# A change to a kernel

A Trainium2 kernel in Tile. Each change is traced through the code before it is run; then its result is given, and at the end why.

## The inputs

From the reference program:

~~~python
D_MODEL = 1024
BATCH = 1
SEQ = 256
DEPTH = 1
GRID_W = 64
CTX_LEN = 256
HEAD_DIM = 64
A_HEADS = 8
A_KV_HEADS = 2
A_GROUP = A_HEADS // A_KV_HEADS
WINDOW = 128
BLOCK = 128
A_SCALE = HEAD_DIM ** -0.5
MLA_HEADS = 8
MLA_NOPE = 64
MLA_ROPE = 32
MLA_V = 64
MLA_Q_LORA = 384
MLA_KV_LORA = 256
MLA_SCALE = (MLA_NOPE + MLA_ROPE) ** -0.5
A_Q_W = A_HEADS * HEAD_DIM
A_KV_W = A_KV_HEADS * HEAD_DIM
PROJ_SPLITS = (A_Q_W, A_Q_W + A_KV_W, A_Q_W + 2 * A_KV_W, A_Q_W + 2 * A_KV_W + MLA_Q_LORA,
               A_Q_W + 2 * A_KV_W + MLA_Q_LORA + MLA_KV_LORA)
PROJ_WIDTH = A_Q_W + 2 * A_KV_W + MLA_Q_LORA + MLA_KV_LORA + MLA_ROPE
MIX_WIDTH = A_HEADS * HEAD_DIM + MLA_HEADS * MLA_V
N_EXPERTS = 32
TOP_K = 4
D_FF = 1024
SWIGLU_LIMIT = 7.0
SWIGLU_ALPHA = 1.702
MOE_BLOCK = 256
ROPE_BASE = 10000.0
EPS = 1e-6
NEG_INF = -1e30
kernel_name = 'hybrid_swa_mla_moe_dit_layer'
_drawn_inputs = setup_inputs
def setup_inputs(seed: int = 0) -> dict:
    key = jax.random.key(seed)
    ks = jax.random.split(key, 24)
    f32 = jnp.float32
    L, D = DEPTH, D_MODEL
    def nrm(k, shape, scale):
        return jax.random.normal(k, shape, f32) * scale
    return {
        'x': nrm(ks[0], (BATCH, SEQ, D), 1.0),
        'c': nrm(ks[1], (BATCH, D), 1.0),
        'ctx': nrm(ks[2], (BATCH, CTX_LEN, D), 1.0),
        'c_ctx': nrm(ks[3], (D,), 1.0),
        'w_ada': nrm(ks[4], (L, D, 6 * D), 0.5 * D ** -0.5),
        'b_ada': nrm(ks[5], (L, 6 * D), 0.02),
        'g_mix_pre': 1.0 + nrm(ks[6], (L, D), 0.1),
        'g_mix_post': 1.0 + nrm(ks[7], (L, D), 0.1),
        'w_in': nrm(ks[8], (L, D, PROJ_WIDTH), D ** -0.5),
        'sink': nrm(ks[9], (L, A_HEADS), 1.0),
        'g_q_a': 1.0 + nrm(ks[10], (L, MLA_Q_LORA), 0.1),
        'w_uq': nrm(ks[11], (L, MLA_Q_LORA, MLA_HEADS * (MLA_NOPE + MLA_ROPE)), MLA_Q_LORA ** -0.5),
        'g_kv_a': 1.0 + nrm(ks[12], (L, MLA_KV_LORA), 0.1),
        'w_ukv': nrm(ks[13], (L, MLA_KV_LORA, MLA_HEADS * (MLA_NOPE + MLA_V)), MLA_KV_LORA ** -0.5),
        'w_o': nrm(ks[14], (L, MIX_WIDTH, D), MIX_WIDTH ** -0.5),
        'g_ffn_pre': 1.0 + nrm(ks[15], (L, D), 0.1),
        'g_ffn_post': 1.0 + nrm(ks[16], (L, D), 0.1),
        'w_router': nrm(ks[17], (L, D, N_EXPERTS), D ** -0.5),
        'b_router': nrm(ks[18], (L, N_EXPERTS), 0.01),
        'w_gate_up': nrm(ks[19], (L, N_EXPERTS, D, 2 * D_FF), D ** -0.5),
        'b_gate_up': nrm(ks[20], (L, N_EXPERTS, 2 * D_FF), 0.02),
        'w_down': nrm(ks[21], (L, N_EXPERTS, D_FF, D), D_FF ** -0.5),
        'b_down': nrm(ks[22], (L, N_EXPERTS, D), 0.02),
    }
def setup_inputs(seed=0):
    import zlib
    import numpy as np
    out = dict(_drawn_inputs(seed))
    spreads = {}
    factors = {'sink': 8.0, 'b_gate_up': 8.0, 'b_down': 8.0, 'g_q_a': 3.477, 'b_router': 4.927}
    for name, (base, spread) in spreads.items():
        noise = np.random.default_rng([zlib.crc32(name.encode()), seed]).standard_normal(out[name].shape)
        drawn = base * np.exp(spread * noise) if base else spread * noise
        out[name] = jnp.asarray(drawn.astype(out[name].dtype))
    for name, factor in factors.items():
        out[name] = (out[name] * factor).astype(out[name].dtype)
    return out
~~~

## The kernel

This version passes the check below. Parts that the changes do not touch are left out, as marked.

~~~python
from contextlib import ExitStack
import concourse.bass as bass
import concourse.tile as tile
from concourse import mybir
from concourse._compat import with_exitstack
F32 = mybir.dt.float32
F32R = mybir.dt.float32r
BF16 = mybir.dt.bfloat16
I32 = mybir.dt.int32
U32 = mybir.dt.uint32
AF = mybir.ActivationFunctionType
ALU = mybir.AluOpType
AX = mybir.AxisListType
PSUM = bass.MemoryType.PSUM
SP = mybir.EngineType.SP
P = 128
D = 1024
KD = D // P
T = 256
NT = T // P
E = 32
TOPK = 4
FF = 1024
CAP = 64
SLOTS = 12
# ... lines 26 to 32 stand in the diff
ALPHA = 1.702
A_SCALE = 64 ** -0.5
B_SCALE = 96 ** -0.5
NEG = -1e30
HEADS_A = [0, 4, 1, 5, 2, 6, 3, 7]
C_ID = 0
C_FOLD = C_ID + P
C_M0 = C_FOLD + CAP
# ... lines 41 to 46 left out
C_EV = C_THR + 1
C_ONE = C_EV + 1
C_END = C_ONE + P
R_CA, R_SA, R_CB, R_SB = 0, 64, 128, 160
R_SINK = 192
R_BR = 200
R_END = 232
G_ADA, G_MPRE, G_QA, G_KVA, G_FPRE, G_SINK = 0, 48, 56, 59, 61, 69
# ... lines 55 to 61 left out
def layer_kernel(ctx, tc, x, cx, cc, wadr, bada, grows, win0, winB, winC, winD, wuqa, wuqb, wukv, wo, wr, wexp, bgu, bgx, bdn, cols, rows, consts, out):
    nc = tc.nc
    V, S, G, PE = nc.vector, nc.scalar, nc.gpsimd, nc.tensor
    cst = ctx.enter_context(tc.tile_pool(name="cst", bufs=1))
    ring = ctx.enter_context(tc.tile_pool(name="ring", bufs=R1))
# ... lines 67 to 69 left out
        return ring.tile([P, 2048], F32, name="slot", tag="slot")
    def wide():
        return ring.tile([P, 2048], F32, name="slot", tag="wide", bufs=2)
# ... lines 73 to 78 left out
    con = cst.tile([P, C_END], F32, name="con")
# ... lines 80 to 87 left out
    nc.sync.dma_start(con, consts)
    ident = con[:, C_ID:C_ID + P]
    fold = con[:, C_FOLD:C_FOLD + CAP]
    iota = con[:, C_IOTA:C_IOTA + P]
    mh = cst.tile([P, 8], F32, name="mh")
    G.memset(mh, -0.5)
    ident_b = cst.tile([P, P], BF16, name="ident_b")
    V.tensor_copy(ident_b, ident)
    tri_b = cst.tile([P, P], BF16, name="tri_b")
    V.tensor_copy(tri_b, con[:, C_TRI:C_TRI + P])
    ones_b = cst.tile([P, P], BF16, name="ones_b")
    V.memset(ones_b, 1.0)
    def rsqrt_mean(ss, n, r2=None):
        r = sm.tile([P, 1], F32, name="rstd", bufs=4)
        V.tensor_scalar(r, ss, 1.0 / n, EPS, op0=ALU.mult, op1=ALU.add)
        if r2 is None:
            r2 = sm.tile([P, 1], F32, name="rstd2", bufs=4)
        G.tensor_tensor(r2, r, mh[:, 0:1], op=ALU.pow)
        return r2
    flip = [0]
    def evac(o, i):
# ... lines 109 to 111 left out
        else:
            S.copy(o, i)
    def split(hi, lo, src, late=False, eng=V):
        a = S.copy(hi, src)
        b = eng.tensor_tensor(lo, src, hi.bitcast(F32), op=ALU.subtract)
# ... lines 117 to 119 left out
    def mm3(o, lhs, rhs, start, stop):
        lh, ll = lhs
        rh, rl = rhs
        PE.matmul(o, lh, rh, start=start, stop=False, skip_group_check=True)
        PE.matmul(o, lh, rl, start=False, stop=False, skip_group_check=True)
        PE.matmul(o, ll, rh, start=False, stop=stop, skip_group_check=True)
# ... lines 126 to 129 left out
    pqa = stA.enter_context(tc.tile_pool(name="pqa", bufs=1))
    stB = ExitStack()
    pq = stB.enter_context(tc.tile_pool(name="pq", bufs=1))
# ... lines 133 to 136 left out
    stQ = ExitStack()
    psb = stQ.enter_context(tc.tile_pool(name="psb", bufs=1, space=PSUM))
    def pmm(shape=(P, 512)):
        return ps.tile(list(shape), F32, name="mm", tag="mm", bufs=4)
    def ptp(shape=(P, 4, P)):
# ... lines 142 to 149 stand in the diff
    wrs = pqa.tile([P, KD, E], F32, name="wrs")
    accs = [pqa.tile([P, D], F32, name=f"accw{i}") for i in range(3)] + [vpost]
    ct = [pqa.tile([P, D], F32, name="ct", tag="ct", bufs=2) for t in range(NT)]
    cqT = pq.tile([P, NT, 3, P], F32, name="cqT", tag="cqT")
    vg = pq.tile([P, 4, 2, 64], F32, name="vg")
    krt = pq.tile([P, 4, 32], F32, name="krt")
    ex = sm.tile([P, KD, 2], F32, name="ex", bufs=1)
    S.activation(ex, ccs, AF.Exp, scale=-1.0)
    V.tensor_scalar(ex, ex, 1.0, None, op0=ALU.add)
    V.reciprocal(ex, ex)
    silu = cst.tile([P, KD, 2], F32, name="silu")
    V.tensor_tensor(silu, ccs, ex, op=ALU.mult)
# ... lines 162 to 165 left out
    S.copy(silu4[:, :, 0:2], silu)
# ... lines 167 to 169 left out
    p1 = st1.enter_context(tc.tile_pool(name="p1", bufs=1, side="right"))
# ... lines 171 to 175 left out
    for q, n in (("a", 3), ("b", 2)):
        p1.tile([P, 2, 1152], F32R, name="ws" + q, tag="ws" + q, bufs=n)
    xraw = [a_.rearrange("p (k j c) -> p k j c", k=4, j=2) for a_ in accs]
    hTl = [p1.tile([P, KD, 2, P], F32R, name=f"hTl{w}") for w in range(2)]
    scr = held(1).rearrange("p (j d) -> p j d", j=2)
    def norm_r(w, j, late=False):
        src = toks[w][j][0]
        ss = sm.tile([P, 1], F32, name="ss", bufs=4)
        a = S.activation(scr[:, j], src, AF.Square, accum_out=ss)
# ... lines 185 to 187 left out
    def norm_t(w, j, r):
        src = toks[w][j][0]
        xn = src if w == 0 else scr[:, j]
        V.tensor_scalar(xn, src, r, None, op0=ALU.mult)
        for g in range(2):
# ... lines 193 to 195 left out
            S.copy(xraw[2 * w + g][:, :, j], p_)
    def fetch(src, n, get=any_slot):
        w = get()
        nc.sync.dma_start(w[:, 0:n], src)
        return w
    def units(tags):
        def load(src, n, use, late=False, eng=V, w=None):
            if w is None:
                w = fetch(src, n)
            m = n // len(use)
            r = []
            for i, q in enumerate(use):
                ei = eng[i] if isinstance(eng, tuple) else eng
                pool, bufs = tags[q]
                pr = pool.tile([P, 2, 1152], F32R, name="ws" + q, tag="ws" + q, bufs=bufs)
                pr = [pr[:, 0, 0:m], pr[:, 1, 0:m]]
                split(pr[0], pr[1], w[:, i * m:(i + 1) * m], late, ei)
                r.append(pr)
            return r
        return load
    def kview(us, c):
        r = []
        for u in us:
            n = u[0].shape[1] // c
            v = [x_[:, 0:n * c].rearrange("p (k c) -> p k c", c=c) for x_ in u]
            r += [[x_[:, k] for x_ in v] for k in range(n)]
        return r
    load1 = units({"a": (p1, 3), "b": (p1, 2)})
    pad = [[pmm((4, 512)) for n in range(2)] for ch in range(2)]
# ... lines 225 to 228 left out
    def ada_mm(ch, s, last):
        if 4 * ch + s in ADA_N:
            w = load_ada(ch * 4 + s)
            for k in range(2):
                for n in range(2):
                    PE.matmul(pad[ch][n], siluz[:, 2 * s + k], w[:, k, n * 512:(n + 1) * 512],
                              start=(s == 0 and k == 0), stop=(last and k == 1), skip_group_check=True)
            return
        us = load1(wadr[ch * 4 + s], 2048, "ab")
        for k in range(2):
            for q in range(2):
                for n in range(2):
                    PE.matmul(pad[ch][n], silu4[:, 2 * s + k], us[k][q][:, n * 512:(n + 1) * 512],
                              start=(s == 0 and k == 0 and q == 0), stop=(last and k == 1 and q == 1),
                              skip_group_check=True)
    for s in range(4):
        for ch in range(2):
            ada_mm(ch, s, s == 3)
# ... lines 247 to 253 stand in the diff
    nc.sync.dma_start(wrs, wr)
    ar_ = held(2).rearrange("p (j d) -> p j d", j=2)
    arow = [ar_[:, j] for j in range(2)]
    pmt = prow((P, 2, KD, 4))
    for ch in range(2):
        for n in range(2):
            evac(arow[ch][0:4, n * 512:(n + 1) * 512], pad[ch][n])
        for k in range(KD):
            PE.transpose(pmt[:, ch, k], arow[ch][0:4, k * P:(k + 1) * P], ident[0:4, 0:4])
    V.tensor_tensor(mod, pmt[:, :, :, 0:2], col[:, G_ADA:G_ADA + 16].rearrange("p (a k) -> p a k", a=2)[:, :, :, None]
                    .to_broadcast([P, 2, KD, 2]), op=ALU.add)
    V.tensor_tensor(mod, mod, pmt[:, :, :, 2:4], op=ALU.add)
    asc = cst.tile([P, KD, 2], F32, name="asc")
    V.scalar_tensor_tensor(asc, mod[:, 1], 1.0, col[:, G_MPRE:G_MPRE + 8][:, :, None].to_broadcast([P, KD, 2]),
                           op0=ALU.add, op1=ALU.mult)
    hTs = []
    def mod_x(w):
        which = toks[w][0][1]
        hi = cst.tile([P, KD, 2, P], F32R, name=f"hTh{w}", tag=f"big{w}")
        for k in range(KD):
            xf = xraw[2 * w + k // 4][:, k % 4]
            sc, bi = asc[:, k, which:which + 1], mod[:, 0, k, which:which + 1]
            V.tensor_scalar(xf, xf, sc, bi, op0=ALU.mult, op1=ALU.add)
            S.copy(hi[:, k], xf)
# ... lines 278 to 288 stand in the diff
    ckvT = [x_.rearrange("p (i k c) -> p i k c", k=2, c=P) for x_ in halves(1024, 0)]
    kv_ = held(1).bitcast(F32R)
    kTg = [kv_[:, 0:512], kv_[:, 512:1024]]
    qTg = [x_.rearrange("p (t j c) -> p t j c", t=NT, c=P) for x_ in halves(1024, 2)]
    def proj(w, ws, n):
        p_ = [pmm((P, n)) for j in range(2)]
        for k in range(KD):
            for j in range(2):
                mm3(p_[j], (hTs[w][0][:, k, j], hTs[w][1][:, k, j]), ws[k], k == 0, k == KD - 1)
        return p_
    def rope(pool, o, i, cos, sin, h, nh):
        a = pool.tile([P, nh, 2, h], F32, name=f"ra{h}{nh}", tag=f"ra{h}", bufs=1)
        b = pool.tile([P, nh, 2, h], F32, name=f"rb{h}{nh}", tag=f"rb{h}", bufs=1)
        cb = cos.rearrange("p (a h) -> p a h", h=h)[:, None].to_broadcast([P, nh, 2, h])
        V.tensor_tensor(a, i, cb, op=ALU.mult)
        for j in range(2):
            sb = sin.rearrange("p (a h) -> p a h", h=h)[:, j][:, None].to_broadcast([P, nh, h])
            V.tensor_tensor(b[:, :, j], i[:, :, 1 - j], sb, op=ALU.mult)
        o = a if o is None else o
        V.tensor_tensor(o, a, b, op=ALU.add)
        return o
    def lowrank(p_, n, dst, sl, gcol):
        ss = sm.tile([P, 1], F32, name="ss", bufs=4)
        cn = pc.tile([P, 384], F32, name="cn")
        S.activation(cn[:, 0:n], p_, AF.Square, accum_out=ss)
        r = rsqrt_mean(ss, n)
        V.tensor_scalar(cn[:, 0:n], p_, r, None, op0=ALU.mult)
        m = n // P
        pt = ptp((P, m, P))
        for k in range(m):
            PE.transpose(pt[:, k], cn[:, k * P:(k + 1) * P], ident)
        for k in range(m):
            g = col[:, gcol + k:gcol + k + 1]
            if dst is cqT:
                S.activation(dst[:, sl, k], pt[:, k], AF.Copy, scale=g)
                continue
            S.activation(dst[0][:, sl, k], pt[:, k], AF.Copy, scale=g)
            V.scalar_tensor_tensor(dst[1][:, sl, k], pt[:, k], g, dst[0].bitcast(F32)[:, sl, k], op0=ALU.mult,
                                   op1=ALU.subtract)
    def stage_b(i, p_):
        t = i - 2
        pv = p_[:, 128:256].rearrange("p (h d) -> p h d", h=2)
        S.copy(vg[:, i], pv)
        kag = pc.tile([P, 2, 2, 32], F32, name="kag")
        kin = p_[:, 0:128].rearrange("p (h a d) -> p h a d", h=2, a=2)
        if t >= 0:
            rope(pc, kag, kin, row[:, t, R_CA:R_CA + 64], row[:, t, R_SA:R_SA + 64], 32, 2)
            rope(sm, krt[:, i].rearrange("p (h a d) -> p h a d", h=1, a=2),
                 p_[:, 256:288].rearrange("p (h a d) -> p h a d", h=1, a=2), row[:, t, R_CB:R_CB + 32],
                 row[:, t, R_SB:R_SB + 32], 16, 1)
        else:
            V.tensor_copy(kag, kin)
            V.tensor_copy(krt[:, i], p_[:, 256:288])
        pt = ptp((P, P))
        PE.transpose(pt, kag.rearrange("p h a d -> p (h a d)"), ident)
        split(kTg[0][:, i * P:(i + 1) * P], kTg[1][:, i * P:(i + 1) * P], pt)
    def stage_a(t, p_):
        qg = rope(pc, None, p_.rearrange("p (h a d) -> p h a d", h=8, a=2), row[:, t, R_CA:R_CA + 64],
                  row[:, t, R_SA:R_SA + 64], 32, 8)
        qf = qg.rearrange("p h a d -> p (h a d)")
        pt = ptp()
        for j in range(4):
            PE.transpose(pt[:, j], qf[:, j * P:(j + 1) * P], ident)
        split(qTg[0][:, t], qTg[1][:, t], pt)
    ones_f = con[:, C_ONE:C_ONE + P]
    ada_n = [0]
    ada_q = []
    def ada_load(pool=None):
        ch, s = divmod(ada_n[0], 4)
        ada_n[0] += 1
        if s == 0:
            G.memset(accs[ch], 0.0)
            nc.sync.dma_start(accs[ch][0:1], bada[ch:ch + 1])
        w = slot() if pool is None else pool.tile([P, 2048], F32, name="ax", tag="ax", bufs=1)
        w = w.rearrange("p (k c) -> p k c", c=D)
        nc.sync.dma_start(w, wadr[8 + ch * 4 + s].rearrange("p (k c) -> p k c", c=D))
        ada_q.append((ch, s, w))
    def ada_do(n=1):
        for _ in range(n):
            ch, s, w = ada_q.pop(0)
            a = accs[ch]
            for k in range(2):
                sk = silu[:, 2 * s + k, 0:1]
                if (ch, s, k) in ADA_G:
                    S.activation(w[:, k], w[:, k], AF.Copy, scale=sk)
                    G.tensor_tensor(a, a, w[:, k], op=ALU.add)
                else:
                    V.scalar_tensor_tensor(a, w[:, k], sk, a, op0=ALU.mult, op1=ALU.add)
    def ada_rest(n, pool=None):
# ... lines 378 to 416 stand in the diff
    p2 = ctx.enter_context(tc.tile_pool(name="p2", bufs=1, side="right", reuse_waits="tile"))
    kTm = [[cst.tile([P, 4, 4 * P], F32R, name=f"kTm{i}", tag=f"big{i}") for i in range(2)],
           [p2.tile([P, 4, 4 * P], F32R, name=f"kTl{i}", tag=f"k{i}") for i in range(2)]]
    qTm = [p2.tile([P, 2, NT, 4, P], F32R, name=f"qTm{i}", tag=f"q{i}") for i in range(2)]
    av = st2.enter_context(tc.tile_pool(name="av", bufs=1, side="right", reuse_waits="tile"))
    vm = av.tile([P, 4, 8, 64], F32, name="vm")
    nsink = sm.tile([P, 8], F32, name="nsink", bufs=1)
    V.tensor_scalar(nsink, row[:, 0, R_SINK:R_SINK + 8], -1.0 / A_SCALE, None, op0=ALU.mult)
    sel = av.tile([P, 4, P], F32R, name="sel")
# ... lines 426 to 436 stand in the diff
        for c in range(2):
            V.tensor_copy(mask_s[64 * h:64 * h + 64, :, c],
                          mask_b[64 * c:64 * c + 64].rearrange("p (t k) -> p t k", t=NT))
    k96 = {}
    def k_mid(i):
        k96[i] = pqa.tile([P, 8, 96], F32, name="k96", tag="ct", bufs=2)
        S.copy(k96[i][:, :, 0:64], pk[i].rearrange("p (h d) -> p h d", h=8))
        S.copy(k96[i][:, :, 64:96], krt[:, i][:, None].to_broadcast([P, 8, 32]))
    def k_flip(i):
        for g in range(2):
            pt = ptp((96, 4, P))
            for j in range(4):
                PE.transpose(pt[:, j], k96[i][:, g * 4 + j], ident)
            ks = slice(i * P, (i + 1) * P)
            split(kTm[0][g][0:96, :, ks], kTm[1][g][0:96, :, ks], pt)
    wq = [fuq[0][:, 0:768], fuq[0][:, 768:1536], fuq[1][:, 0:768]]
    q96 = {}
    def q_up(n, t):
        q96[n, t] = pqa.tile([P, 4, 96], F32, name="q96", tag="ct", bufs=2)
        pq_ = prow((P, 4, 96))
        for k in range(3):
            PE.matmul(pq_, cqT[:, t, k], wq[k][:, n * 384:(n + 1) * 384], start=(k == 0), stop=(k == 2))
        rope(sm, q96[n, t][:, :, 64:96].rearrange("p h (a d) -> p h a d", a=2),
             pq_[:, :, 64:96].rearrange("p h (a d) -> p h a d", a=2), row[:, t, R_CB:R_CB + 32],
             row[:, t, R_SB:R_SB + 32], 16, 4)
        S.copy(q96[n, t][:, :, 0:64], pq_[:, :, 0:64])
    def q_flip(n, t):
        pt = ptp((96, 4, P))
        for j in range(4):
            PE.transpose(pt[:, j], q96[n, t][:, j], ident)
        split(qTm[n][0:96, 0, t], qTm[n][0:96, 1, t], pt)
    wv = []
    def v_split():
        r = slot().bitcast(F32R)
        split(r[:, 0:1024], r[:, 1024:2048], fuq[1][:, 768:1792], eng=G)
        wv.extend([[r[:, k * 512:(k + 1) * 512], r[:, 1024 + k * 512:1536 + k * 512]] for k in range(2)])
    def v_up(i):
        pv = up(i, prow(), wv).rearrange("p (h d) -> p h d", h=8)
        S.copy(vm[:, i], pv)
# ... lines 476 to 481 left out
    oT = {}
    def load_wo(i):
        w = wide()
        nc.sync.dma_start(w, wo[i])
        for k in range(2):
            wov[2 * i + k] = w[:, k * 1024:(k + 1) * 1024]
# ... lines 488 to 493 stand in the diff
        gs_[ch] = pqa.tile([P, D], F32, name="gs", tag="ct", bufs=2)
        S.dma_start(gs_[ch], bass.AP(tensor=grows.tensor, offset=grows.offset + (0 if ch == 0 else 1) * D,
                                             ap=[[0, P], [1, D]]))
    def spread1(ch):
        a, gs = accs[ch], gs_[ch]
        for n in range(2):
            sl = slice(n * 512, (n + 1) * 512)
# ... lines 501 to 508 stand in the diff
        o = vcol[:, ch - 1]
# ... lines 510 to 535 stand in the diff
            s_ = pmm((P, 512))
            PE.matmul(s_, qTm[n][0:96, 0, t, j], kTm[0][n][0:96, j], start=True, stop=True)
            V.tensor_reduce(mxs[n][:, t, j:j + 1], s_, axis=AX.X, op=ALU.max)
    def shift(g):
        m = mxs[g]
        if g == "a":
            m4 = m.rearrange("p t (h c) -> p t h c", h=2)[:, :, :, 0:4]
            V.scalar_tensor_tensor(m4, m4, -1.0, nsink.rearrange("p (h j) -> p h j", h=2)[:, None].to_broadcast([P, NT, 2, 4]),
                                   op0=ALU.mult, op1=ALU.min)
        else:
            V.tensor_scalar(m[:, :, 0:4], m[:, :, 0:4], -1.0, None, op0=ALU.mult)
        p_ = pmm((P, T))
        for t in range(NT):
            PE.transpose(p_[:, t * P:(t + 1) * P], m[:, t], ident)
        r = rows_[g] = av.tile([P, T], F32R, name="nmax", tag="nmax", bufs=2)
        S.copy(r, p_)
        if g == "a":
            for h in range(2):
                ess[h] = av.tile([P, T], F32, name=f"es{h}")
                S.activation(ess[h], r.bitcast(F32), AF.Exp, scale=A_SCALE, bias=col[:, G_SINK + h:G_SINK + h + 1])
    pT_ = {}
    pa_ = {}
    def weights(u):
        a = u < 4
        pT_[u] = [av.tile([P, 4, T], F32, name="pT", bufs=4) for h in range(2)]
        for g in range(2):
            st = [pmm((P, 2, T)) for h in range(2)]
            for kk in range(2):
                kt = 2 * g + kk
                ks = slice(kt * P, (kt + 1) * P)
                ops = []
                for h in range(2):
                    if a:
                        k_ = [x_[HALF[h], ks] for x_ in kTg]
                        q_ = [x_[HALF[h], :, u] for x_ in qTg]
                        sl, r = sel[HALF[h], u], rows_["a"][HALF[h]]
                    else:
                        n, j = divmod(2 * (u - 4) + h, 4)
                        k_ = [x_[n][0:96, j, ks] for x_ in kTm]
                        q_ = [qTm[n][0:96, i, :, j] for i in range(2)]
                        sl, r = sel[0:96, j], rows_[n][0:96]
                    ops.append([(k_[0], q_[0]), (k_[0], q_[1]), (k_[1], q_[0]), (sl, r)])
                for i in range(4):
                    for h in range(2):
                        PE.matmul(st[h][:, kk], *ops[h][i], start=(kk == 0 and i == 0), stop=(i == 3 and not (a and g)),
                                  skip_group_check=True)
                if a and g:
                    t = 3 - kt
                    for c in range(2):
                        for h in range(2):
                            PE.matmul(st[h][:, kk, t * P + c * 64:t * P + c * 64 + 64], mask_s[HALF[h], t, c],
# ... lines 587 to 600 stand in the diff
            for h in range(2):
                vs = vg[:, kt, h] if u < 4 else vm[:, kt, 2 * (u - 4) + h]
                PE.matmul(po[HALF[h], 0], vs, pT[h][:, kt], start=(kt == 0), stop=(kt == 3), skip_group_check=True)
        for h in range(2):
            PE.matmul(po[HALF[h], 1], ones_f[:, 0:64], pa[h][:, 0], start=False, stop=(u >= 4), skip_group_check=True)
        if u < 4:
            for h in range(2):
# ... lines 608 to 616 stand in the diff
                PE.matmul(y[t][n], oT[k][:, t * P:(t + 1) * P], wov[k][:, n * 512:(n + 1) * 512],
                          start=(k == 0), stop=(k == KD - 1), skip_group_check=True)
    rings2 = []
    slots = {}
    tag = {"b0": "big0", "b1": "big1", "d0": "held0", "d1": "held1", "d2": "held2"}
    def load(e, js):
        for j in js:
            q = RSEQ[len(slots) % len(RSEQ)]
            if q in "rw":
                w = slot() if q == "r" else wide()
            elif q == "x":
                w = rings2[0].tile([P, 2048], F32, name="slot2", tag="slot2")
            else:
                w = (cst if q in tag else p2).tile([P, 2048], F32, name="slot2", tag=tag.get(q, q))
            slots[e, j] = w
            nc.sync.dma_start(w, wexp[e * SLOTS + j])
    def ada(n):
        for _ in range(n):
            if ada_n[0] < 16:
                ada_load()
            if ada_q:
                ada_do()
    stM.close()
    stM.enter_context(tc.manual_schedule(engines={SP, *[getattr(mybir.EngineType, e_) for e_ in MANX]}))
    ada_load()
    ada_load()
# ... lines 643 to 731 stand in the diff
    ring2 = ctx.enter_context(tc.tile_pool(name="ring2", bufs=R2, side="right", reuse_waits="tile"))
    rings2.append(ring2)
    load(1, range(1, 4))
    load(0, range(8, 12))
    stN = ExitStack()
    nx = stN.enter_context(tc.tile_pool(name="nx", bufs=2, reuse_waits="tile"))
    masks = []
    hs = [slice(n * 512, (n + 1) * 512) for n in range(2)]
    yv = [pqa.tile([P, D], F32, name="yv", tag="ct", bufs=2) for t in range(NT)]
# ... lines 741 to 744 left out
    def sums(src, n, o=None):
        s1 = sm.tile([P, 1], F32, name="ss", bufs=4)
        V.tensor_tensor(s1, src[:, 0:1], src[:, 1:2], op=ALU.add)
# ... lines 748 to 752 left out
    def ysq(t, n):
        S.activation(sq, y[t][n], AF.Square, accum_out=ssy[t][:, n:n + 1])
    def ymul(t, n):
        V.tensor_tensor(yv[t][:, hs[n]], y[t][n], vmix[:, hs[n]], op=ALU.mult)
    def xa(t, n):
        V.scalar_tensor_tensor(xt[t][:, hs[n]], yv[t][:, hs[n]], rs[t], xt[t][:, hs[n]], op0=ALU.mult, op1=ALU.add)
        S.activation(sq, xt[t][:, hs[n]], AF.Square, accum_out=ssx[t][:, n:n + 1])
    def xb(t, n):
        p_ = pmm((P, 4, P))
        for k in range(4):
            PE.transpose(p_[:, k], xt[t][:, (n * 4 + k) * P:(n * 4 + k + 1) * P], ident)
        S.copy(hT[t][n], p_)
    def logit(t, n):
        if n == 0:
            pls[t] = pmm((P, E))
# ... lines 768 to 770 left out
    def top(t):
        lg = sm.tile([P, E], F32, name="lg")
        V.scalar_tensor_tensor(lg, pls[t], r2[t], rb, op0=ALU.mult, op1=ALU.add)
# ... lines 774 to 780 left out
        V.tensor_tensor(eq, con[:, C_E32:C_E32 + E][:, None].to_broadcast([P, TOPK, E]),
                        f8[:, :, None].to_broadcast([P, TOPK, E]), op=ALU.is_equal)
        mk = sm.tile([P, E], BF16, name="mk")
        V.tensor_reduce(mk, eq.rearrange("p j e -> p e j"), axis=AX.X, op=ALU.max)
        masks.append(mk)
        tk[t] = v8, eq
    def place(t):
        pp = pmm((P, E))
        for u_ in range(t):
            PE.matmul(pp, ones_b, masks[u_], start=(u_ == 0), stop=False)
        PE.matmul(pp, tri_b, masks[t], start=(t == 0), stop=True)
        tk["p", t] = pp
    def pos(t):
        pp = tk["p", t]
        V.scalar_tensor_tensor(posm[t], pp, 1.0, masks[t], op0=ALU.add, op1=ALU.mult)
        V.tensor_scalar(posm[t], posm[t], -1.0, None, op0=ALU.add)
    def weigh(t):
        v8, eq = tk[t]
        nv = sm.tile([P, 1], F32, name="nv")
        V.tensor_scalar(nv, v8[:, 0:1], -1.0, None, op0=ALU.mult)
        w4 = sm.tile([P, TOPK], F32, name="w4")
        sw = sm.tile([P, 1], F32, name="sw")
        S.activation(w4, v8[:, 0:TOPK], AF.Exp, bias=nv, accum_out=sw)
        V.reciprocal(sw, sw)
        V.tensor_scalar(w4, w4, sw, None, op0=ALU.mult)
        V.tensor_tensor(eq, eq, w4[:, :, None].to_broadcast([P, TOPK, E]), op=ALU.mult)
        V.tensor_reduce(wtok[t], eq.rearrange("p j e -> p e j"), axis=AX.X, op=ALU.add)
        ri = sm.tile([P, 1], F32, name="ri")
        V.reciprocal(ri, r2[t])
        V.tensor_scalar(wtr[t], wtok[t], ri, None, op0=ALU.mult)
# ... lines 811 to 814 left out
    oh0 = [sm.tile([P, 2, CAP], F32, name=f"oh{t}", bufs=1) for t in range(NT)]
    def hot(t):
        for i in range(2):
            V.tensor_scalar(oh0[t][:, i], iota[:, 0:CAP], posm[t][:, i:i + 1], r2[t], op0=ALU.is_equal, op1=ALU.mult)
    def warm(n):
        p_ = pmm((P, 2 * P))
        for i in range(n):
            PE.matmul(p_, ident_b, mask_b, start=True, stop=True)
# ... lines 823 to 832 left out
    S.dma_start(bg, bgu)
    def px_tile():
        return pm.tile([P, 4, P], F32, name="px", tag="px", bufs=1)
    class Gather:
        def __init__(self, cols_, eng, oh=None):
            self.cols, self.eng, self.ne = cols_, eng, len(cols_)
            if oh is None:
                oh = [mo.tile([P, 2, CAP], F32, name="oh", tag=f"oh{t}") for t in range(NT)]
                for i, (pos_ap, w_ap) in enumerate(cols_):
                    for t in range(NT):
                        eng.tensor_scalar(oh[t][:, i], iota[:, 0:CAP], pos_ap(t), r2[t], op0=ALU.is_equal, op1=ALU.mult)
            self.oh = oh
            self.x = mo.tile([P, KD, 2, CAP], F32, name="xg", tag="xg")
            self.ctt = []
        def pick(self, px, g):
            ne = self.ne
            for k in range(4):
                kk = g * 4 + k
                for t in range(NT):
                    PE.matmul(px[:, k, 0:ne * CAP], xt[t][:, kk * P:(kk + 1) * P],
                              self.oh[t][:, 0:ne].rearrange("p e c -> p (e c)"),
                              start=(k == 0 and t == 0), stop=(t == NT - 1), skip_group_check=True)
        def keep(self, px, g, spread=False):
            ne = self.ne
# ... lines 857 to 863 stand in the diff
        def take(self, g):
            px = px_tile()
            self.pick(px, g)
            self.keep(px, g)
        def place(self, i):
            ctt = mo.tile([P, NT, P], F32, name="ctt", tag=f"ctt{i}")
            px = px_tile()
            for t in range(NT):
                wo_ = mo.tile([P, 2, CAP], F32, name="wo_", tag=f"wo{t}", bufs=1)
                self.eng.tensor_scalar(wo_, self.oh[t][:, i][:, None].to_broadcast([P, 2, CAP]),
                                       self.cols[i][1](t), None, op0=ALU.mult)
                PE.transpose(px[:, t], wo_.rearrange("p a c -> p (a c)"), ident)
            S.copy(ctt, px[:, 0:NT])
            self.ctt.append(ctt)
    def gemm(pt, wk, lhs, ks, after=None):
        for k in ks:
            for h in range(2):
                PE.matmul(pt[HALF[h]], lhs(k), wk(k, h), start=(k == 0), stop=(k == KD - 1), skip_group_check=True)
    def pw_tile():
        return pm.tile([P, 512], F32, name="pw", tag="pw", bufs=2)
    def evict(pt, name):
        y = mo.tile([P, 512], F32, name=name, tag="gy", bufs=GYB)
        S.copy(y, pt)
        return y
    def flip_z(gu):
        pf = pm.tile([P, 4, 2, CAP], F32, name="pf", tag="pf", bufs=1)
# ... lines 890 to 892 left out
    def swiglu(pf, bias, actT, c):
        z = mo.tile([P, 4, 2, CAP], F32, name="z")
        V.tensor_tensor(z, pf, bias[:, :, :, None].to_broadcast([P, 4, 2, CAP]), op=ALU.add)
        zg, zl = z[:, :, 0], z[:, :, 1]
        V.tensor_scalar(zg, zg, LIMIT, None, op0=ALU.min)
        sg = mo.tile([P, 4, CAP], F32, name="sg")
        S.activation(sg, zg, AF.Sigmoid, scale=ALPHA)
        V.tensor_scalar(zl, zl, LIMIT, -LIMIT, op0=ALU.min, op1=ALU.max)
        V.tensor_tensor(sg, zg, sg, op=ALU.mult)
        V.scalar_tensor_tensor(actT[:, 4 * c:4 * c + 4], zl, 1.0, sg, op0=ALU.add, op1=ALU.mult)
    def scatter(y, ctt, last=False):
        for t in range(NT):
            for n in range(2):
                PE.matmul(acc[t][n], ctt[HALF[n], t], y[HALF[n]], start=False, stop=last, skip_group_check=True)
    def act_tile():
        return mo.tile([P, KD, CAP], F32, name="actT")
# ... lines 909 to 911 left out
    def pre(p, eng=G, oh=None):
        es = (2 * p, 2 * p + 1)
        g = Gather([(lambda t, e=e: posm[t][:, e:e + 1], lambda t, e=e: wtr[t][:, e:e + 1]) for e in es], eng, oh)
        for i, e in enumerate(es):
# ... lines 916 to 920 left out
    def first(t):
# ... lines 922 to 925 left out
        for n in range(2):
            PE.matmul(acc[t][n], wT, bd[:, n * 512:(n + 1) * 512], start=True, stop=False, skip_group_check=True)
    bd = mo.tile([E, D], F32, name="bd", tag="xg")
    S.dma_start(bd, bdn)
    g0 = pre(0, V, oh0)
# ... lines 931 to 937 stand in the diff
    flag = cst.tile([P, 1], F32, name="flag")
    cnt = cst.tile([1, 1], I32, name="cnt")
    def count():
        mk3 = []
        for t in range(NT):
# ... lines 943 to 946 left out
        for t in range(NT):
            PE.matmul(px[0:NL, 0:1], mk3[t].rearrange("p a e -> p (a e)"), ones_b[:, 0:1], start=(t == 0),
                      stop=(t == NT - 1), skip_group_check=True)
        V.tensor_tensor(flag[0:NL], px[0:NL, 0:1], con[0:NL, C_THR:C_THR + 1], op=ALU.is_gt)
        PE.matmul(px[0:1, 1:2], flag[0:NL], con[0:NL, C_ONE:C_ONE + 1], start=True, stop=True,
                  skip_group_check=True)
# ... lines 953 to 977 left out
    def loads(n):
        for q in order[:n]:
            if q not in slots:
                load(q[0], (q[1],))
    G_(0, 0, LOW)
    G_(0, 0, HIGH)
    for e in range(E):
        loads(12 * e + 12)
        nxt = e + 1 < E
        if e == 0:
# ... lines 988 to 996 left out
            for i in range(2):
                g0.place(i)
# ... lines 999 to 1022 left out
    def finish():
        ssy = [sm.tile([P, 2], F32, name="ssy") for t in range(NT)]
        f = [slot() for t in range(NT)]
        for t in range(NT):
            for n in range(2):
                S.activation(f[t][:, D + n * 512:D + n * 512 + 512], acc[t][n], AF.Square, accum_out=ssy[t][:, n:n + 1])
# ... lines 1029 to 1042 left out
        before = ov[:, NL:NL + 1]
# ... lines 1044 to 1095 left out
def _layout(i):
# ... lines 1097 to 1110 left out
    kb = np.concatenate([win[:, :, 512:768], win[:, :, 1408:1440]], 2).reshape(2, 4, P, 288)
# ... lines 1112 to 1149 left out
    con = np.zeros((P, C_END), f)
# ... lines 1151 to 1181 left out
~~~

## The check

Each version is built for the chip and then run in the instruction-level simulator with its race detector on. The run must end, and the outputs must be finite and agree with the reference within bounds. A version can fail by a data race, a semaphore race, a deadlock, NaN or inf, wrong values, a read of memory that it has not written, or a refusal by the build. The simulator fills memory that was never written with NaN and refuses most reads of bytes that still belong to an earlier tile. Tile gives a tile its slot at its first write; tiles of one tag take their slots in the order in which the code first writes them, while other ready work may be reordered; a deadlock over slots is found when the kernel is built.

## Change 1, to the kernel above

~~~diff
--- before.py
+++ after.py
@@ -26,7 +26,7 @@
 R1 = 3
 R2 = 4
 RSEQ = ("d0", "d1", "d2", "r", "r", "r", "k0", "q0", "b0", "k1", "q1", "b1", "w", "w", "x", "x", "x", "x")
-ADA_G = {(c, s, 0) for c in (1, 2, 3) for s in range(4)}
+ADA_G = set()
 ADA_N = {0, 4, 2, 3, 7}
 EPS = 1e-6
 LIMIT = 7.0
@@ -142,8 +142,6 @@
         return psb.tile(list(shape), F32, name="tp", tag="tp", bufs=2)
     def prow(shape=(P, 512)):
         return psb.tile(list(shape), F32, name="pr", tag="pr", bufs=2)
-    onesr = pqa.tile([P, P], F32R, name="onesr")
-    S.copy(onesr, con[:, C_ONE:C_ONE + P])
     mask_b = pqa.tile([P, 2 * P], BF16, name="mask_b")
     V.tensor_copy(mask_b, con[:, C_M0:C_M0 + 2 * P])
     row = pqa.tile([P, NT, R_END], F32, name="row")
@@ -247,7 +245,7 @@
         if s < 2:
             load_x(0, s)
     nc.sync.dma_start(col, cols)
-    fC = fetch(winC, 2048)
+    fB = [fetch(winB[i], 1152) for i in range(2)]
     load_x(1, 0)
     load_x(1, 1)
     nc.sync.dma_start(row, rows)
@@ -278,11 +276,10 @@
             (G if k % 4 == 3 else V).tensor_tensor(hTl[w][:, k], xf, hi.bitcast(F32)[:, k], op=ALU.subtract)
         hTs.append((hi, hTl[w]))
     mod_x(0)
-    wC = kview(load1(None, 2048, "ab", w=fC), 256)
+    wB = kview(load1(None, 1152, "a", w=fB[0]) + load1(None, 1152, "b", eng=G, w=fB[1]), 288)
     for j in range(2):
         norm_t(1, j, norm_r(1, j))
     mod_x(1)
-    wB = kview(load1(winB[0], 1152, "a", True) + load1(winB[1], 1152, "b", True, G), 288)
     def halves(n, i):
         r = held(i).bitcast(F32R)
         return [r[:, i * n:(i + 1) * n] for i in range(2048 // n)]
@@ -378,39 +375,60 @@
         for _ in range(n):
             ada_load(pool)
             ada_do()
+    HALF = [slice(0, CAP), slice(CAP, P)]
+    mxs = {"a": pq.tile([P, NT, P], F32, name="mxa")}
+    G.memset(mxs["a"], 0.0)
+    def top_a(j, t):
+        s_ = [pmm((P, 512)) for h in range(2)]
+        kb = 3 - t
+        for h in range(2):
+            PE.matmul(s_[h][:, kb * P:(kb + 1) * P], ident_b, mask_b[:, t * P:(t + 1) * P], start=True, stop=False,
+                      skip_group_check=True)
+        for h in range(2):
+            PE.matmul(s_[h], qTg[0][HALF[h], t, j], kTg[0][HALF[h]], start=False, stop=True, skip_group_check=True)
+        for h in range(2):
+            V.tensor_reduce(mxs["a"][:, t, 64 * h + j:64 * h + j + 1], s_[h], axis=AX.X, op=ALU.max)
+    fA = [fetch(win0[i], 2048) for i in range(2)]
     for w in range(2):
-        for j, p_ in enumerate(proj(w, wC, 256)):
-            lowrank(p_, 256, ckvT, 2 * w + j, G_KVA)
+        for j, p_ in enumerate(proj(w, wB, 288)):
+            stage_b(2 * w + j, p_)
+    wA = kview(load1(None, 2048, "aa", w=fA[0]) + load1(None, 2048, "ba", w=fA[1]), 512)
     ada_load(p1)
-    fA = [fetch(win0[i], 2048) for i in range(2)]
+    fC = fetch(winC, 2048)
     fD = [fetch(winD[i], 1536) for i in range(2)]
+    pA = proj(1, wA, 512)
+    for j in range(2):
+        stage_a(j, pA[j])
     ada_do()
-    wA = kview(load1(None, 2048, "aa", w=fA[0]) + load1(None, 2048, "ba", w=fA[1]), 512)
+    wC = kview(load1(None, 2048, "ab", w=fC), 256)
     ada_load(p1)
     fkv = fetch(wukv, 1024, wide)
     fuq = [fetch(wuqa, 1536, wide)]
     for w in range(2):
-        for j, p_ in enumerate(proj(w, wB, 288)):
-            stage_b(2 * w + j, p_)
+        for j, p_ in enumerate(proj(w, wC, 256)):
+            lowrank(p_, 256, ckvT, 2 * w + j, G_KVA)
+        for t in range(NT):
+            top_a(w, t)
     ada_do()
     ada_load(p1)
     fuq += [fetch(wuqb, 1792, wide)]
     wD = kview(load1(None, 1536, "ba", w=fD[0]) + load1(None, 1536, "bb", w=fD[1]), 384)
-    pA = proj(1, wA, 512)
+    pD = proj(1, wD, 384)
+    for j in range(2):
+        lowrank(pD[j], 384, cqT, j, G_QA)
+    for t in range(NT):
+        top_a(2, t)
     ada_do()
     ada_load(p1)
-    pD = proj(1, wD, 384)
-    ada_do()
-    for j in range(2):
-        stage_a(j, pA[j])
-    for j in range(2):
-        lowrank(pD[j], 384, cqT, j, G_QA)
     ws = kview(load1(None, 1024, "a", w=fkv), 512)
     def up(i, p_, ws):
         for k in range(2):
             mm3(p_, (ckvT[0][:, i, k], ckvT[1][:, i, k]), ws[k], k == 0, k == 1)
         return p_
-    pk = [up(i, prow() if i < 2 else pmm(), ws) for i in range(4)]
+    for t in range(NT):
+        top_a(3, t)
+    ada_do()
+    pk = {i: up(i, prow() if i < 2 else pmm(), ws) for i in (2, 3, 0, 1)}
     st1.close()
     stC.close()
     st2 = ExitStack()
@@ -426,11 +444,9 @@
     for h in range(2):
         hp = slice(64 * h, 64 * h + 64)
         S.copy(sel[hp], ident[hp, 64 * h:64 * h + 4][:, :, None].to_broadcast([64, 4, P]))
-    mxs = {}
     def clear(g):
         mxs[g] = av.tile([P, NT, P], F32, name="mx", tag="mx", bufs=2)
         G.memset(mxs[g], 0.0)
-    clear("a")
     clear(0)
     mask_s = av.tile([P, NT, 2, P], BF16, name="mask_s")
     for h in range(2):
@@ -488,6 +504,7 @@
     vmix = accs[0]
     rb = cst.tile([P, E], F32, name="rb")
     vcol = cst.tile([P, 2, KD], F32, name="vcol")
+    wrt = accs[1][:, 512:512 + E]
     wrb = accs[1][:, 0:KD * E].rearrange("p (k e) -> p k e", e=E)
     gs_ = {}
     def spread0(ch):
@@ -501,8 +518,9 @@
             p_ = pmm((P, 512))
             PE.matmul(p_, ones_f, a[:, sl], start=True, stop=True)
             V.tensor_tensor(a[:, sl], p_, gs[:, sl], op=ALU.mult)
+    pcol = {}
     def column(ch):
-        p_ = pmm((P, KD))
+        pcol[ch] = p_ = pmm((P, KD))
         for k in range(KD):
             PE.matmul(p_[:, k:k + 1], accs[ch][:, k * P:(k + 1) * P], ones_f[:, 0:1], start=(k == 0), stop=(k == KD - 1),
                       skip_group_check=True)
@@ -510,26 +528,16 @@
         if ch == 1:
             V.tensor_copy(o, p_)
             V.tensor_tensor(wrb, wrs, o[:, :, None].to_broadcast([P, KD, E]), op=ALU.mult)
-            p_ = pmm((P, E))
-            for k in range(KD):
-                PE.matmul(p_, ones_f, wrb[:, k], start=(k == 0), stop=(k == KD - 1))
-            V.tensor_tensor(rb, p_, row[:, 0, R_BR:R_BR + E], op=ALU.add)
+            V.tensor_reduce(wrt, wrb.rearrange("p k e -> p e k"), axis=AX.X, op=ALU.add)
         else:
             V.scalar_tensor_tensor(o, p_, 1.0, col[:, G_FPRE:G_FPRE + KD], op0=ALU.add, op1=ALU.mult)
             V.tensor_tensor(wrs, wrs, o[:, :, None].to_broadcast([P, KD, E]), op=ALU.mult)
-    HALF = [slice(0, CAP), slice(CAP, P)]
+    def router_bias():
+        p_ = pmm((P, E))
+        PE.matmul(p_, ones_f, wrt, start=True, stop=True)
+        V.tensor_tensor(rb, p_, row[:, 0, R_BR:R_BR + E], op=ALU.add)
     rows_ = {}
     ess = {}
-    def top_a(j, t):
-        s_ = [pmm((P, 512)) for h in range(2)]
-        kb = 3 - t
-        for h in range(2):
-            PE.matmul(s_[h][:, kb * P:(kb + 1) * P], ident_b, mask_b[:, t * P:(t + 1) * P], start=True, stop=False,
-                      skip_group_check=True)
-        for h in range(2):
-            PE.matmul(s_[h], qTg[0][HALF[h], t, j], kTg[0][HALF[h]], start=False, stop=True, skip_group_check=True)
-        for h in range(2):
-            V.tensor_reduce(mxs["a"][:, t, 64 * h + j:64 * h + j + 1], s_[h], axis=AX.X, op=ALU.max)
     def top_b(h):
         n, j = divmod(h, 4)
         for t in range(NT):
@@ -587,14 +595,14 @@
                                       ident_b[HALF[h], HALF[h]], start=False, stop=True, skip_group_check=True)
             for h in range(2):
                 S.activation(pT_[u][h][:, 2 * g:2 * g + 2], st[h], AF.Exp, scale=A_SCALE if a else B_SCALE)
+        adds(u)
     def adds(u):
         pa_[u] = [av.tile([P, 2, T], F32, name="pa", bufs=3) for h in range(2)]
         for h in range(2):
-            eng, pa = (V if h else G), pa_[u][h]
-            eng.tensor_tensor(pa, pT_[u][h][:, 0:2], pT_[u][h][:, 2:4], op=ALU.add)
-            eng.tensor_tensor(pa[:, 0], pa[:, 0], pa[:, 1], op=ALU.add)
+            pa = pa_[u][h]
+            G.tensor_tensor(pa, pT_[u][h][:, 0:2], pT_[u][h][:, 2:4], op=ALU.add)
+            G.tensor_tensor(pa[:, 0], pa[:, 0], pa[:, 1], op=ALU.add)
     def values(u):
-        adds(u)
         pT, pa = pT_.pop(u), pa_.pop(u)
         po = pmm((P, 2, T))
         for kt in range(4):
@@ -608,9 +616,10 @@
                 PE.matmul(po[HALF[h], 1], sel.bitcast(F32)[:, u, 0:64], ess[h], start=False, stop=True,
                           skip_group_check=True)
         rz = av.tile([P, T], F32, name="rz", bufs=1)
-        V.reciprocal(rz, po[:, 1])
         oT[u] = av.tile([P, T], F32, name="of", bufs=OFB)
-        V.tensor_tensor(oT[u], po[:, 0], rz, op=ALU.mult)
+        for c in ([slice(0, P), slice(P, T)] if u == 7 else [slice(0, T)]):
+            V.reciprocal(rz[:, c], po[:, 1, c])
+            V.tensor_tensor(oT[u][:, c], po[:, 0, c], rz[:, c], op=ALU.mult)
     def mix(k):
         for t in range(NT):
             for n in range(2):
@@ -643,89 +652,88 @@
     v_split()
     k_mid(2)
     k_mid(3)
-    for i in (2, 3):
-        top_a(i - 2, 0)
-        k_flip(i)
-        top_a(i - 2, 1)
+    shift("a")
+    weights(0)
+    k_flip(2)
+    q_up(0, 0)
+    weights(1)
+    k_flip(3)
     k_mid(0)
+    values(0)
+    q_flip(0, 0)
     k_mid(1)
-    for i in (0, 1):
-        top_a(i + 2, 0)
-        k_flip(i)
-        top_a(i + 2, 1)
     v_up(0)
-    q_up(0, 0)
-    v_up(1)
-    shift("a")
-    clear(1)
-    weights(0)
-    q_flip(0, 0)
-    q_up(0, 1)
-    v_up(2)
-    ada(1)
-    weights(1)
-    v_up(3)
-    q_flip(0, 1)
-    q_up(1, 0)
-    values(0)
     ada(1)
     weights(2)
+    k_flip(0)
+    q_up(0, 1)
+    values(1)
+    v_up(1)
+    k_flip(1)
+    ada(1)
+    q_up(1, 0)
+    weights(3)
+    q_flip(0, 1)
+    q_up(1, 1)
+    values(2)
+    v_up(2)
     q_flip(1, 0)
-    q_up(1, 1)
-    values(1)
+    clear(1)
+    v_up(3)
+    load_wo(0)
+    q_flip(1, 1)
+    values(3)
+    load_wo(1)
     ada(1)
-    load_wo(0)
-    weights(3)
-    q_flip(1, 1)
-    values(2)
-    load_wo(1)
     load(0, range(0, 3))
     open_y()
-    ada(1)
     top_b(0)
+    top_b(1)
     mix(0)
     spread0(0)
-    top_b(1)
     top_b(2)
+    top_b(3)
     ada(1)
+    mix(1)
+    load_wo(2)
+    shift(0)
+    top_b(4)
+    top_b(5)
+    mix(2)
     column(1)
-    top_b(3)
-    mix(1)
-    values(3)
+    weights(4)
     ada(1)
-    load_wo(2)
-    top_b(4)
-    shift(0)
-    mix(2)
+    top_b(6)
+    top_b(7)
+    mix(3)
+    load_wo(3)
     ada(1)
-    weights(4)
+    router_bias()
     spread1(0)
-    top_b(5)
-    mix(3)
+    shift(1)
+    weights(5)
     ada(1)
-    load_wo(3)
-    weights(5)
-    top_b(6)
     values(4)
-    column(2)
-    top_b(7)
-    mix(4)
-    ada(2)
-    shift(1)
-    spread0(3)
-    values(5)
     ada(1)
     weights(6)
+    mix(4)
     ada(1)
+    column(2)
+    values(5)
+    spread0(3)
+    ada(1)
+    load(0, range(3, 6))
+    weights(7)
     mix(5)
+    ada(1)
+    values(6)
+    load(0, range(6, 8))
+    load(1, range(0, 1))
+    ada(1)
+    mix(6)
     assert ada_n[0] == 16 and not ada_q
-    load(0, range(3, 8))
-    load(1, range(0, 1))
-    weights(7)
-    values(6)
+    values(7)
     spread1(3)
-    mix(6)
-    values(7)
     mix(KD - 1)
     st2.close()
     stB.close()
@@ -857,7 +865,7 @@
             for k in range(4):
                 kk = g * 4 + k
                 o, i = self.x[:, kk, 0:ne].rearrange("p e c -> p (e c)"), px[:, k, 0:ne * CAP]
-                if spread and k % 2:
+                if spread:
                     V.tensor_scalar(o, i, vcol[:, 1, kk:kk + 1], vcol[:, 0, kk:kk + 1], op0=ALU.mult, op1=ALU.add)
                 else:
                     S.activation(o, i, AF.Identity, scale=vcol[:, 1, kk:kk + 1], bias=vcol[:, 0, kk:kk + 1])
@@ -931,7 +939,7 @@
     pxs = [acc[0][g].rearrange("p (k c) -> p k c", c=P) for g in range(2)]
     for g in range(2):
         g0.pick(pxs[g], g)
-        g0.keep(pxs[g], g, True)
+        g0.keep(pxs[g], g, g == 0)
     for t in range(NT):
         weigh(t)
     NL = 3 * E
~~~

### Trace

1. Hunks in order.
- ADA_G becomes empty, so `ada_do` always takes its Vector branch.
- `onesr` goes.
- `fC` is replaced by `fB`, two 1152-wide fetches.
- wB is now split in place of wC before `norm_t(1, j, ...)`.
- The projection block is reordered to B, A, C, D. `mxs["a"]` moves to pool `pq`, and `top_a` moves up among the projections. `pk` becomes a dict built in order 2, 3, 0, 1 (tags "pr" and "mm").
- `clear("a")` goes.
- `wrt` is accs[1][:, 512:544], and `column(1)` reduces into it. `router_bias` holds the matmul.
- `adds` moves from `values` into `weights`, all on G (tag "pa").
- `values(7)` works in two column halves.
- The issue list of the attention phase is rewritten (tags "ct", "pr", "mm", "pT", "pa", "of").
- `keep` spreads by g instead of by odd k.

2. ADA_G and the ada count. Does each chunk finish before its use? The projection block has four `ada_load(p1)` and four `ada_do()`, so chunk 0 is done. Two `ada_load()` follow. In the new list the dos are: 5 after `v_up(0)`, 6 after `k_flip(1)`, 7 after `load_wo(1)`, 8 after `top_b(3)`. `column(1)` comes after 8, so chunk 1 (loads 4 to 7) is complete. Then 9 after `weights(4)`, 10 after `load_wo(3)`, 11 after `weights(5)`, 12 after `values(4)`, 13 after `mix(4)`; `column(2)` needs 12. Then 14, 15 and 16 come before the assert. `assert ada_n[0] == 16 and not ada_q` holds, and `spread1(3)` comes after 16.

3. `onesr`: does a printed line still use it? The printed matmuls take `ones_f` or `ones_b`. No printed use remains; left-out lines cannot be judged.

4. Projections. kTg is written by `stage_b` for i = 0 to 3, and qTg by `stage_a` for both t, before the first `top_a(0, 0)`. `mxs["a"]` is written by `G.memset(mxs["a"], 0.0)` before the reduces, and `shift("a")` reads it later. `top_a` writes columns 64h+j for j = 0 to 3: calls (0,t), (1,t), (2,t), (3,t) cover all of them. `HALF` is now defined before `top_a`. The fetch slots depend on `any_slot`, whose lines are left out; no verdict rests on them.

5. `wrt`: `wrb` covers columns 0 to 255 of accs[1] and `wrt` 512 to 543, so they are disjoint. `column(1)` has read accs[1] by matmul before either is written, and Tile tracks that. Summing over k before the all-ones matmul gives the same sum over partitions and k. `rb` is written at `router_bias` before `top`. This is sound.

6. `adds` on G: operands pT and pa are SBUF tiles of `av`, so GpSimd's lack of a PSUM port, which the Trainium skill states on its page "PSUM — Partial Sum Buffer", is not touched. Tag "pa" has 3 buffers. `weights(0)` and `weights(1)` ask for 4, so the fourth waits for the end of `values(0)`. `values(0)` needs pa_[0], pT_[0], vg and ess, none of which comes after that fourth tile. Tag "pT" with 4: `weights(2)` follows `values(0)`, `weights(3)` follows `values(1)`, `weights(4)` follows `values(3)`, `weights(6)` follows `values(4)`, `weights(7)` follows `values(5)`. Never more than two pairs are live.

7. Tag "of" has OFB buffers. `values(0)` to `values(3)` now all precede `mix(0)`, so four oT tiles are live at once. The old list had three. OFB's line is left out, so this stays open.

8. PSUM tag "pr", `bufs=2`. Who holds the two buffers as the new list starts? `pk = {i: up(i, prow() if i < 2 else pmm(), ws) for i in (2, 3, 0, 1)}` puts pk[0] and pk[1] in "pr", both of its slots, and pk[2], pk[3] in "mm". The printed reader of pk[i] is `S.copy(k96[i][:, :, 0:64], pk[i]...)` in `k_mid(i)`. So the "pr" slots come free only after `k_mid(0)` and `k_mid(1)`.

9. The first trips of the new list: `k_mid(2)`, `k_mid(3)`, `shift("a")`, `weights(0)`, `k_flip(2)`, `q_up(0, 0)`, `weights(1)`, `k_flip(3)`, `k_mid(0)`. `q_up(0, 0)` does `pq_ = prow((P, 4, 96))`, the next tile in "pr" after pk[0] and pk[1]. Its first write is the matmul `PE.matmul(pq_, cqT[:, t, k], ...)`, which must wait until pk[0] or pk[1] is released, that is for `k_mid(0)` or `k_mid(1)`. In the old list `k_mid(0)` and `k_mid(1)` came before `v_up(0)` and `q_up(0, 0)`, so the two slots were already being emptied.

10. Could `k_mid(0)` simply be moved ahead of `q_up(0, 0)` as ready work? It writes `k96[0]`, tag "ct", bufs 2. The "ct" order in the code is k96[2], k96[3], q96[0,0], k96[0], then k96[1]. Tiles of one tag are first written in that order, so k96[0] cannot be written before q96[0,0] is.

11. What writes q96[0,0] first? Both writers read pq_: the `rope(sm, q96[n, t][:, :, 64:96]..., pq_[:, :, 64:96]...)` add, whose a and b come from pq_, and `S.copy(q96[n, t][:, :, 0:64], pq_[:, :, 0:64])`. Neither can run before the matmuls fill pq_.

12. The circle: pq_ needs a "pr" slot, so it waits for `k_mid(0)` or `k_mid(1)`. Both write "ct" tiles that follow q96[0,0], and q96[0,0] waits for pq_. No other printed line releases pk[0] or pk[1]. A third slot does not exist: mm 4, tp 2 and pr 2 are all 8 banks. `k_flip(2)` does free a "ct" slot, so that tag is not short of space; its order alone closes the circle.

13. The rest, briefly. Past this point the "ct" sequence would turn over two slots: each `q_flip` or `k_flip` precedes the second tile after it. "nmax" with 2 is fine, since `shift(1)` follows `weights(3)`, the last reader of group a's row. "mx" now holds only 0 and 1. The halves of `values(7)` cover columns 0 to 255 of rz and oT. `keep` with g == 0 puts all four tiles on Vector with the same formula, reading PSUM as its one tensor input with [P,1] scalars. No fault there.

14. Weighing. The slot circle between "pr" and "ct" at `q_up(0, 0)` holds on every schedule and is met while slots are handed out at build time, ahead of any simulated value. OFB is only a possible second case of the same kind. The forecast is a deadlock reported at the build.

Verdict before the run: it deadlocks (chance of passing: 4 in 100).

### Result

The version deadlocked.

~~~text
DeadlockException: Deadlock detected!
Tile slot_1264 (needed by I-1265, InstDMACopy from kernel.py::361) is waiting for a slot of tag 'slot' (without tag= or offset=, a tile's tag is its name) of pool 'ring' (bufs=3); all of that tag's slots are held by slot_1051, slot_1053, slot_1055.
Tile pr_1145 (needed by I-1146, InstMatmult from kernel.py::474) is waiting for a slot of tag 'pr' (without tag= or offset=, a tile's tag is its name) of pool 'psb' (bufs=2); all of that tag's slots are held by pr_1003, pr_1010.
If the tiles on a line above must be live at the same time, raise bufs= for their tag or give some of them another tag.
  line 1186, in kernel: with tile.TileContext(nc, **_TC) as tc:
~~~

## Trying a fix

Steps 8 to 12 found it: pr_1145 is the pq_ of q_up(0, 0), and pr_1003 and pr_1010 are pk[0] and pk[1]. The waiting slot_1264 belongs to an ada_load. A repair must write k96[0] before q96[0,0]; exchanging the two calls needs no extra slot.

~~~diff
--- before.py
+++ after.py
@@ -656,8 +656,8 @@
     weights(0)
     k_flip(2)
-    q_up(0, 0)
+    k_mid(0)
     weights(1)
     k_flip(3)
-    k_mid(0)
+    q_up(0, 0)
     values(0)
     q_flip(0, 0)
~~~

k_mid(0) reuses the "ct" slot that k_flip(2) empties and frees pk[0]; q_up(0, 0) then has a "pr" slot, and its q96 follows k_flip(3). At most two "ct" tiles are live through the rest of the list. The fourth "pa" tile waits only for values(0). The main risk is OFB: four oT tiles precede mix(0), and with three buffers top_b(0) and top_b(1) could close a circle. That is a real but smaller chance. Chance of passing: 77 in 100.

The patched version deadlocked.

~~~text
DeadlockException: Deadlock detected!
Tile slot_1600 (needed by I-1601, InstDMACopy from kernel.py::361) is waiting for a slot of tag 'slot' (without tag= or offset=, a tile's tag is its name) of pool 'ring' (bufs=3); all of that tag's slots are held by slot_1264, slot_1389, slot_1552.
Tile mm_1579 (needed by I-1580, InstMatmult from kernel.py::545) is waiting for a slot of tag 'mm' (without tag= or offset=, a tile's tag is its name) of pool 'ps' (bufs=4); all of that tag's slots are held by mm_1531, mm_1570, mm_1573, mm_1576.
Tile of_1545 (needed by I-1547, InstTensorTensor from kernel.py::622) is waiting for a slot of tag 'of' (without tag= or offset=, a tile's tag is its name) of pool 'av' (bufs=3); all of that tag's slots are held by of_1243, of_1364, of_1494.
If the tiles on a line above must be live at the same time, raise bufs= for their tag or give some of them another tag.
[cut]
~~~

### A second try, on top of the first

The "pr" wait is gone; the OFB circle that it hid, feared in the forecast, now shows. Tag "of" has 3 buffers. Reading the numbers by order, of_1243, of_1364 and of_1494 are oT[0] to oT[2], and of_1545 is oT[3], which the change's list puts before mix(0), the reader that frees oT[0]. Its TensorTensor holds po, likely mm_1531. Behind it, the reduces of top_b(0) and of top_b(1)'s first t keep mm_1570, mm_1573 and mm_1576; mm_1579 is top_b(1)'s second tile, ahead of mix(0) in the list. The ring line is an ada_load held up by unfinished ada_do calls. A repair must free oT[0] before oT[3] is needed. Moving values(3) behind mix(0) does so without more SBUF. The message is cut.

~~~diff
--- before.py
+++ after.py
@@ -683,5 +683,4 @@
     load_wo(0)
     q_flip(1, 1)
-    values(3)
     load_wo(1)
     ada(1)
@@ -691,4 +690,5 @@
     top_b(1)
     mix(0)
+    values(3)
     spread0(0)
     top_b(2)
~~~

Three oT tiles are live before mix(0) and three after values(3); mix(1) to mix(3) free those before values(4). Each later value tile follows an earlier mix. Tags "pT" and "pa" are untouched by the move, since weights(4) still comes later, and top_b(0) and top_b(1) run with all four "mm" buffers turning over. The fourth "pa" tile always waits on a values call whose matmuls need nothing later on G. A hidden engine order or SBUF total remains the risk. Chance of passing: 82 in 100.

The patched version passed the check.

The run confirms both moves together, in the build and the simulator; it was not run on a chip. Alone, the first move deadlocked again, and the second was not tried alone. The patch cures both circles and gives up only the earlier places of `q_up(0, 0)` and `values(3)`. Two claims are too strong. "A repair must write k96[0] before q96[0,0]": taking `pq_` from `pmm()` would open that circle too. "A repair must free oT[0] before oT[3] is needed": that holds only while "of" keeps 3 buffers and "mm" has too few slots for `po` and the `top_b` tiles ahead of `mix(0)`.

## Why change 1 failed

The rule that decides the first circle is the one stated with the check: tiles of one tag are first written in code order. Before the change, `k_mid(0)` and `k_mid(1)` stood ahead of `v_up(0)` and `q_up(0, 0)`, so both "pr" slots were emptied before a new tile of the tag was asked for.

The second fault is one of count. A tag with N buffers cannot take tile N + 1 until one of the first N has had its last use, and that use must not stand behind work that the new tile holds up. Before the change, `mix(0)` and `mix(1)` stood ahead of `values(3)`, so three buffers of "of" were enough. The change put `values(3)` ahead of `mix(0)`, with `top_b(0)` and `top_b(1)` in between. Each call takes two "mm" tiles, and with `po` that makes five for four slots. The reduces that would empty those tiles stand behind the product that writes oT[3], and `mix(0)` stands behind the matmul that wants the fifth tile. That neither engine passes its waiting instruction is inferred from the message, since the printed lines do not show which engines besides SP keep the code's order.

The "slot" lines are likely consequences of these circles: `manual_schedule` names SP in print, but `MANX`, which names the other engines, is left out.

On a chip. The build stops while the instructions are being ordered, so no program exists and nothing reaches a chip.

The trace in hindsight. The forecast of a deadlock at the build was right, and steps 8 to 12 decided it. Recounted: four `ada_do` among the projections, then twelve to the assert; "ct" order k96[2], k96[3], q96[0, 0], k96[0]; PSUM 4 + 2 + 2 = 8.

The trace did not foresee the "slot" wait. Step 7 left OFB open, and step 14 called it a possible second case of the same kind. The first try's run settled it: "of" has 3 buffers, and the list wanted four oT tiles before `mix(0)`. What the trace did not count is the "mm" tiles of `top_b(0)` and `top_b(1)` between `values(3)` and `mix(0)`. In the patched version three oT tiles precede `mix(0)`. Step 3's left-out lines are borne out only in so far as the patched version passes.

To carry over. When an issue list is reordered, write out each tag's first-write order beside its `bufs`. Check that no new tile of a full tag is asked for ahead of the readers that free it, when those readers write tiles queued, in another tag, behind a tile that is filled from it, or stand behind work that the waiting tile holds up. A count that rests on an unprinted `bufs` is a second suspect to carry along, since the first deadlock can hide it.
